# A change to a kernel

A Trainium2 kernel in Tile. Each change is traced through the code before it is run; then its result is given, and at the end why.

## The inputs

From the reference program:

~~~python
D_MODEL = 1024
BATCH = 1
SEQ = 256
DEPTH = 2
N_MIXERS = 2
N_SSM_LAYERS = (DEPTH + 1) // 2
N_ATTN_LAYERS = DEPTH // 2
SSM_WIDTH = D_MODEL
SSM_GROUP = 16
SSM_GROUPS = SSM_WIDTH // SSM_GROUP
SSM_STATE = 64
DT_MIN = 1e-3
DT_MAX = 1e-1
HEAD_DIM = 128
N_HEADS = D_MODEL // HEAD_DIM
ATTN_WIDTH = N_HEADS * HEAD_DIM
ROT_DIM = HEAD_DIM // 4
ROPE_THETA = 500000.0
MOBA_BLOCK = 256
MOBA_TOPK = 3
Q_CHUNK = 128
NORM_EPS = 1e-6
MLA_HEADS = 8
MLA_NOPE = 64
MLA_ROPE = 32
MLA_V = 64
MLA_Q_RANK = 256
MLA_KV_RANK = 128
Q_BLOCK = 128
CONV_CH = 512
CONV_WIDTH = 31
RET_HEADS = 4
RET_DK = 128
RET_DV = 256
RET_CHUNK = 128
FFN_HIDDEN = -(-8 * D_MODEL // (3 * 256)) * 256
N_BRANCH = 3
ROPE_BASE = 10000.0
EPS = 1e-6
IN_SPLITS = (MLA_Q_RANK, MLA_KV_RANK, MLA_ROPE, 2 * CONV_CH,
             RET_HEADS * RET_DK, RET_HEADS * RET_DK, RET_HEADS * RET_DV, RET_HEADS * RET_DV,
             N_BRANCH * D_MODEL)
_drawn_inputs = setup_inputs
def setup_inputs(seed=0):
    out = dict(first_inputs(seed))
    for name, value in second_inputs(seed + 1).items():
        if name != "x":
            out[name + "_2"] = value
    return out
def setup_inputs(seed=0):
    import zlib
    import numpy as np
    out = dict(_drawn_inputs(seed))
    spreads = {}
    factors = {'norm_g': 3.538,
     'ssm_a_re': 43.493,
     'ssm_b_glu': 8.0,
     'attn_q_gain': 8.0,
     'attn_k_gain': 8.0,
     'ln_ffn_post_2': 16.783,
     'mla_q_norm_2': 21.819,
     'mla_kv_norm_2': 8.0,
     'conv_ln_g_2': 22.512,
     'conv_ln_b_2': 23.856,
     'ret_gn_g_2': 27.552,
     'ln_mix_post_2': 8.0,
     'ln_ffn_pre_2': 3.658,
     'conv_b_dw_2': 8.0,
     'ret_decay_logits_2': 29.72}
    for name, (base, spread) in spreads.items():
        noise = np.random.default_rng([zlib.crc32(name.encode()), seed]).standard_normal(out[name].shape)
        drawn = base * np.exp(spread * noise) if base else spread * noise
        out[name] = __import__('jax').numpy.asarray(drawn.astype(out[name].dtype))
    for name, factor in factors.items():
        out[name] = (out[name] * factor).astype(out[name].dtype)
    return out
~~~

## The kernel

This version passes the check below. Parts that the changes do not touch are left out, as marked.

~~~python
from contextlib import ExitStack
from collections import deque
import itertools
import math
import numpy as np
import concourse.bass as bass
import concourse.tile as tile
from concourse import mybir
F32 = mybir.dt.float32
F32R = mybir.dt.float32r
I32 = mybir.dt.int32
AF = mybir.ActivationFunctionType
ALU = mybir.AluOpType
AX = mybir.AxisListType
PSUM = bass.MemoryType.PSUM
DRAM = bass.MemoryType.DRAM
EPS = 1e-6
TAPS = 3
AHEAD = 4
EARLY = 3
ORDER = "k1 z1 q0 k0 v0 z0 q1 v1".split()
RATES = [1, 1, 1, 1, 1, 1, 2, 2]
C = 512
KT = 2
TWO_PI_HI, TWO_PI_MID, TWO_PI_LO = 6.28125, 0.0019350051879882812, 3.019916050561733e-07
MAGIC = 12582912.0
def col_layout():
    off, n = {}, 0
    for name, w in (("norm_g", 16), ("mix_pre", 16), ("ffn_pre", 16), ("mcg", 6),
                    ("dw", 248), ("dwb", 8), ("cln_g", 8), ("cln_b", 8), ("b_glu", 8), ("d", 8)):
        off[name] = n
        n += w
    return off, n
def row_layout():
    off, n = {}, 0
    for name, w in (("q_gain", 128), ("k_gain", 128), ("decay", 16), ("inv_m", 16), ("inv_r", 64)):
        off[name] = n
        n += w
    return off, n
COL, NCOL = col_layout()
ROW, NROW = row_layout()
class Net:
    def __init__(self, ctx, tc, I):
        self.tc, self.nc, self.I = tc, tc.nc, I
        nc = self.nc
        pool = lambda name, bufs, **k: ctx.enter_context(tc.tile_pool(name=name, bufs=bufs, **k))
# ... lines 47 to 55 left out
        self.load_after = self.split_after = self.wi = None
        self.n = 0
    def stage(self, pages, temps, raws=0, halves=0):
        if getattr(self, "ctx0", None):
            self.ctx0.close()
        self.ctx0 = ExitStack()
        self.temps = temps
        self.wn, self.more = {}, {"raw": raws, "hi": halves, "lo": halves}
        self.bp = self.ctx0.enter_context(self.tc.tile_pool(name=self.nm("bp"), bufs=pages))
        self.sp = self.ctx0.enter_context(self.tc.tile_pool(name=self.nm("sp"), bufs=2))
    def xpage(self):
        return [self.xp.tile([128, 1024], F32, tag="x", name=self.nm("x")) for _ in range(2)]
    def nm(self, s):
        self.n += 1
        return f"{s}_{self.n}"
    def page(self, shape, name, dt=F32):
        assert int(np.prod(shape[1:])) <= 1024, shape
        return self.bp.tile(shape, dt, tag="q4", name=self.nm(name))
    def tmp(self, shape, tag, bufs=None, dt=F32):
        n = int(np.prod(shape[1:]))
        assert n <= 512, shape
        if n > 32:
            tag, bufs = "pg", self.temps
        elif n <= 8:
            tag, bufs = "t8", 32
        else:
            tag, bufs = "t32", 16
        return self.sp.tile(shape, dt, tag=tag, name=self.nm(tag), **({"bufs": bufs} if bufs else {}))
    def small(self):
        return self.sm.tile([128, C], F32, tag="sm", name=self.nm("sm"))
    def acc(self):
        return self.mm.tile([128, C], F32, tag="mm", name=self.nm("mm"))
    def pump(self):
        self.drain(self.soon)
        for _ in range(self.rate):
            if self.fill:
                self.fill.popleft()()
        for _ in range(self.rate2):
            if self.fill2:
                (self.fill2.popleft() or (lambda: None))()
    def drain(self, q):
        while q:
            q.popleft()()
# ... lines 99 to 112 left out
    def wbuf(self, tag):
        i = self.wn[tag] = self.wn.get(tag, -1) + 1
        more = self.more.get(tag, 0)
        pool, bufs = (self.wp, 4) if i % (4 + more) < 4 else (self.sp, more)
        return pool.tile([128, KT, C], F32 if tag == "raw" else F32R, tag=tag, name=self.nm(tag), bufs=bufs)
    def wtile(self, src, kn, nn, pre=True):
        if pre and self.pre:
            return self.pre.popleft()
        nc = self.nc
        raw, hi, lo = (self.wbuf(t) for t in ("raw", "hi", "lo"))
        r, h, l = raw[:, :kn, :nn], hi[:, :kn, :nn], lo[:, :kn, :nn]
        with self.tc.issue_after(self.load_after.ins) if self.load_after else ExitStack():
            nc.sync.dma_start(r, src.rearrange("(k p) n -> p k n", p=128))
        after = self.split_after
        if self.wi is not None:
            if self.wi >= EARLY:
                after = None, self.pn_split[1]
            self.wi += 1
            if self.wi == 12:
                self.wi = None
        with self.tc.issue_after(after[0].ins) if after and after[0] else ExitStack():
            nc.scalar.activation(h, r, AF.Copy)
        with self.tc.issue_after(after[1].ins) if after else ExitStack():
            self.last_lo = nc.vector.tensor_tensor(l, r, h.bitcast(F32), op=ALU.subtract)
        return hi, lo
    def mm3(self, out, xh, xl, wh, wl, first, last):
        nc = self.nc
        nc.tensor.matmul(out, xh, wh, start=first, stop=False)
        nc.tensor.matmul(out, xh, wl, start=False, stop=False)
        nc.tensor.matmul(out, xl, wh, start=False, stop=last)
    def gemm(self, xs, W, c0, ncols, evac, pts=None):
        KB = len(xs)
        pts = [self.acc(), self.acc()]
        for k0 in range(0, KB, KT):
# ... lines 147 to 157 left out
    def split(self, dh, dl, src, scale=None):
        nc = self.nc
        if scale is None:
            nc.scalar.activation(dh, src, AF.Copy)
            nc.vector.tensor_tensor(dl, src, dh.bitcast(F32), op=ALU.subtract)
        else:
            a = nc.scalar.activation(dh, src, AF.Copy if isinstance(scale, float) else AF.Identity, scale=scale)
            self.last_split = a, nc.vector.scalar_tensor_tensor(dl, src, scale, dh.bitcast(F32), op0=ALU.mult, op1=ALU.subtract)
    def transposed(self, t, row, pages, nb, gains=None, scale=None):
        nc = self.nc
        for b0 in range(0, nb, 4):
# ... lines 169 to 181 left out
    def pages(self, nb, name="xT"):
        return [(self.page([128, min(4, nb - b), 256], name + "h", F32R), self.page([128, min(4, nb - b), 256], name + "l", F32R))
                for b in range(0, nb, 4)]
    def blocks(self, pages):
        return [(h[:, b, :], l[:, b, :]) for h, l in pages for b in range(h.shape[1])]
# ... lines 187 to 205 left out
    def out_rows(self, xs, W, x, post, out=None):
        nc = self.nc
        KB = len(xs)
# ... lines 209 to 211 left out
        pts = [[self.acc(), self.acc()] for _ in range(2)]
        late = deque()
        def product(t, n, k0, kn, hi, lo):
            s = slice(t * 128, t * 128 + 128)
            for k in range(kn):
                xh, xl = xs[k0 + k]
                self.mm3(pts[t][n], xh[:, s], xl[:, s], hi[:, k, :], lo[:, k, :], k0 + k == 0, k0 + k == KB - 1)
        tiles = [(k0, n) for k0 in range(0, KB, KT) for n in range(2)]
        for i, (k0, n) in enumerate(tiles):
# ... lines 221 to 253 left out
    def rsqrt1(self, v):
        nc = self.nc
        ts, stt = nc.vector.tensor_scalar, nc.vector.scalar_tensor_tensor
        y, w, u, z, w2, r = (self.tmp([128, 1], "r1") for _ in range(6))
        ts(y.bitcast(I32), v.bitcast(I32), -0.5, 1597463007.0, op0=ALU.mult, op1=ALU.add)
        stt(w, y, v, y, op0=ALU.mult, op1=ALU.mult)
        stt(u, w, -10.0 / 3, w, op0=ALU.add, op1=ALU.mult)
        stt(z, u, 5.0, y, op0=ALU.add, op1=ALU.mult)
        stt(w2, z, v, z, op0=ALU.mult, op1=ALU.mult)
        stt(r, w2, -64.0 / 3, z, op0=ALU.add, op1=ALU.mult)
        return r
    def brow(self, src, n, tag):
        t = self.page([128, n], tag)
        self.nc.scalar.dma_start(t, src.to_broadcast([128, n]) if src.shape[0] == 1 else src)
        return t
    def consts(self):
        nc, I = self.nc, self.I
        first = self.cp.tile([128, 232], F32, name="first")
        nc.scalar.dma_start(first, I["c_first"])
        self.ident, self.g0, self.prm = first[:, :128], first[:, 128:136], first[:, 136:]
        self.col = self.cp.tile([128, NCOL], F32, name="colp")
        nc.scalar.dma_start(self.col, I["c_cols"])
    def consts2(self):
        nc, I = self.nc, self.I
        self.row = self.sp.tile([128, NROW], F32, tag="rowp", name="rowp", bufs=1)
        nc.scalar.dma_start(self.row, I["c_rows"].to_broadcast([128, NROW]))
        self.mask = self.sp.tile([128, 128], F32, tag="mask", name="mask", bufs=1)
        nc.scalar.dma_start(self.mask, I["c_mask"])
        self.rope1 = self.sp.tile([128, 2, 2, 16], F32, tag="rope1", name="rope1", bufs=1)
        nc.scalar.dma_start(self.rope1, I["c_rope1"])
    def colp(self, name, i, w):
        o = COL[name] + i * w
        return self.col[:, o:o + w]
    def rowp(self, name, w):
        o = ROW[name]
        return self.row[:, o:o + w]
    def sincos(self, out_c, out_s, ang, tag, after=None):
        nc = self.nc
        sh = list(ang.shape)
# ... lines 293 to 307 left out
    def tables2(self):
        nc, I = self.nc, self.I
        late = lambda: self.tc.issue_after(self.last_lo.ins)
        pos_i = self.sp.tile([128, 2], I32, tag="pos_i", name="pos_i", bufs=1)
        nc.scalar.dma_start(pos_i, I["positions_2"].rearrange("b (t p) -> p (b t)", p=128))
        pos = self.sp.tile([128, 2], F32, tag="pos", name="pos", bufs=1)
# ... lines 314 to 316 left out
        self.cs = self.sp.tile([128, 2, 2, 80], F32, tag="cs", name="cs", bufs=1)
# ... lines 318 to 338 left out
        self.lg = self.sp.tile([128, 16], F32, tag="lg", name="lg", bufs=1)
# ... lines 340 to 344 left out
        self.dist = self.sp.tile([128, 2, 2, 256], F32, tag="dist", name="dist", bufs=1)
# ... lines 346 to 350 left out
    def raw_tiles(self, W, c0, ncols, KB):
        return [W[k0 * 128:(k0 + KT) * 128, c0 + n0:c0 + n0 + C] for k0 in range(0, KB, KT) for n0 in range(0, ncols, C)]
    def load_raw(self):
        tag = ("raw", "hi", "lo")[self.raw_n % 3]
        self.raw_n += 1
        raw = self.wbuf(tag).bitcast(F32)
        self.nc.sync.dma_start(raw, self.todo.popleft().rearrange("(k p) n -> p k n", p=128))
        self.pre.append(raw)
    def gemm_raw(self, xs, ncols, evac, after=None):
        nc = self.nc
        pts = [self.acc() for _ in range(ncols // 256)]
        tiles = [(k0, n0) for k0 in range(0, len(xs), KT) for n0 in range(0, ncols, C)]
        def tile(k0, n0):
            def go(after=after):
                raw = self.pre.popleft()
                for b in range(4):
                    o = pts[n0 // 256 + b // 2][:, (b % 2) * 256:(b % 2) * 256 + 256]
                    for k in range(KT):
                        with self.tc.issue_after(after.ins) if after else ExitStack():
                            self.last_raw = nc.tensor.matmul(o, raw[:, k, b * 128:b * 128 + 128], xs[k0 + k], start=k0 + k == 0 and b % 2 == 0,
                                                             stop=k0 + k == len(xs) - 1, skip_group_check=True)
                if self.todo:
                    self.load_raw()
                self.pump()
                if (k0, n0) == tiles[-1]:
                    for b in range(ncols // 128):
                        evac(b, pts[b // 2][:, (b % 2) * 256:(b % 2) * 256 + 256])
            return go
        return [tile(*t) for t in tiles]
    def gemm_t(self, xs, W, c0, ncols, evac, order=None):
        KB = len(xs)
        nc = self.nc
        order = order or range(0, KB, KT)
        pts = [self.acc() for _ in range(ncols // 256)]
        for k0 in order:
            for n0 in range(0, ncols, C):
                hi, lo = self.wtile(W[k0 * 128:(k0 + KT) * 128, c0 + n0:c0 + n0 + C], KT, C)
                for b in range(4):
                    o = pts[n0 // 256 + b // 2][:, (b % 2) * 256:(b % 2) * 256 + 256]
                    for k in range(KT):
                        xh, xl = xs[k0 + k]
                        wh, wl = hi[:, k, b * 128:b * 128 + 128], lo[:, k, b * 128:b * 128 + 128]
                        first, last = k0 == order[0] and k == 0, k0 == order[-1] and k == KT - 1
                        nc.tensor.matmul(o, wh, xh, start=first and b % 2 == 0, stop=False, skip_group_check=True)
                        nc.tensor.matmul(o, wh, xl, start=False, stop=False, skip_group_check=True)
                        nc.tensor.matmul(o, wl, xh, start=False, stop=last, skip_group_check=True)
                self.pump()
        for b in range(ncols // 128):
            evac(b, pts[b // 2][:, (b % 2) * 256:(b % 2) * 256 + 256])
    def s5_params(self):
        nc = self.nc
# ... lines 402 to 404 left out
        mk = lambda n, k=1: self.sp.tile([128, k, 32], F32, tag="s5" + n, name="s5" + n, bufs=1)
# ... lines 406 to 426 left out
        pw = self.sp.tile([128, 3, 32, 5], F32, tag="s5pw", name="s5pw", bufs=1)
# ... lines 428 to 430 left out
        def neg(k, n):
            ts(pw[:, 0, :, k:k + n], pw[:, 2, :, k:k + n], -1.0, None, op0=ALU.mult)
        def times(out, a, n, re, im):
            sh = [128, 2, 32, n]
            m = [self.sp.tile(sh, F32, tag="s5m%d" % n, name=self.nm("s5m"), bufs=2) for _ in range(2)]
            tt(m[0], a[:, 1:3], re[:, None].to_broadcast(sh), op=ALU.mult)
            tt(m[1], a[:, 0:2], im[:, None].to_broadcast(sh), op=ALU.mult)
            tt(out, m[0], m[1], op=ALU.add)
        neg(1, 1)
        bc = lambda a, n: a.to_broadcast([128, 32, n])
        ts(nr, pw[:, 1, :, 1], -1.0, None, op0=ALU.add)
        for k, n in ((1, 1), (2, 2)):
            times(pw[:, 1:3, :, k + 1:k + 1 + n], pw[:, :, :, 1:1 + n], n, bc(pw[:, 1, :, k:k + 1], n), bc(pw[:, 2, :, k:k + 1], n))
            neg(k + 1, n)
        ni = pw[:, 2, :, 1]
# ... lines 446 to 452 left out
        pf = self.sp.tile([128, 2, 32, 4], F32, tag="s5pf", name="s5pf", bufs=1)
        times(pf, pw[:, :, :, 0:4], 4, bc(t1[:, 0, :, None], 4), bc(t1[:, 1, :, None], 4))
        ps = [self.sp.tile([128, 32, 4], F32, tag="s5ps", name="s5ps", bufs=2) for _ in range(2)]
        tt(ps[0], pf[:, 0], pf[:, 1], op=ALU.add)
        tt(ps[1], pw[:, 1, :, 1:5], pw[:, 2, :, 1:5], op=ALU.add)
        self.Pf, self.Pc = (pf[:, 0], pf[:, 1], ps[0]), (pw[:, 1, :, 1:5], pw[:, 2, :, 1:5], ps[1])
        self.a8 = self.sp.tile([128, 2, 64], F32, tag="s5a8", name="s5a8", bufs=1)
        self.Q = self.sp.tile([128, 3, 16, 32], F32, tag="s5Q", name="s5Q", bufs=1)
        for o in range(2):
            nc.scalar.activation(self.a8[:, o].rearrange("p (r a) -> p r a", r=2), pw[:, 1 - o:3 - o, :, 4], AF.Copy)
        nc.scalar.activation(self.Q[:, :, 0, :], pw[:, :, :, 4], AF.Copy)
        yield
    def s5_x(self, src, name):
        x = self.page([128, 2, 32, 16], name)
        self.nc.vector.tensor_tensor(x[:, 0], src[:, 1], src[:, 0], op=ALU.subtract)
        self.nc.vector.scalar_tensor_tensor(x[:, 1], src[:, 0], -1.0, src[:, 1], op0=ALU.mult, op1=ALU.subtract)
        return x
    def s5_pows(self):
        v, Q = self.nc.vector, self.Q
        for n in (1, 2, 4, 8):
            sh = [128, 2, n, 32]
            m = [self.sp.tile([128, 512], F32, tag="s5pr", name=self.nm("s5q"), bufs=2)[:, :64 * n].rearrange("p (o k a) -> p o k a", o=2, k=n)
                 for _ in range(2)]
            for i in range(2):
                for o in range(2):
                    v.tensor_tensor(m[i][:, o], Q[:, 1 - i + o, 0:n], Q[:, 1 + i, n - 1:n, :].to_broadcast([128, n, 32]), op=ALU.mult)
            v.tensor_tensor(Q[:, 1:3, n:2 * n], m[0], m[1], op=ALU.add)
            v.tensor_scalar(Q[:, 0, n:2 * n], Q[:, 2, n:2 * n], -1.0, None, op0=ALU.mult)
    def cprod(self, q, P, Z, Zx):
        s = slice(8 * q, 8 * q + 8)
        sh = [128, 8, 4, 16]
        pw = lambda a: a[:, s, :, None].to_broadcast(sh)
        zz = lambda a: a[:, s, None, :].to_broadcast(sh)
        k = [self.sp.tile(sh, F32, tag="cmv", name=self.nm("cm"), bufs=3) for _ in range(3)]
        tt = self.nc.vector.tensor_tensor
        tt(k[0], pw(P[2]), zz(Z[:, 0]), op=ALU.mult)
        tt(k[2], pw(P[1]), zz(Zx[:, 1]), op=ALU.mult)
        tt(k[1], pw(P[0]), zz(Zx[:, 0]), op=ALU.mult)
        return k
    def s5_w(self, q):
        k = self.cprod(q, self.Pf, self.bc[0], self.Bx)
        w = [self.ws[:, q, i] for i in range(2)]
        for i in range(2):
            self.nc.vector.tensor_tensor(w[i].rearrange("p a b -> p (a b)"), k[0].rearrange("p a b c -> p (a b c)"),
                                         k[2 - i].rearrange("p a b c -> p (a b c)"), op=ALU.add)
        return w
    def s5_wt(self, W, q, w, after):
        nc = self.nc
        for i in range(2):
            pt = self.small()
            with self.tc.issue_after(after.ins):
                for j in range(4):
                    nc.tensor.transpose(pt[:, j * 128:(j + 1) * 128], w[i][:, j], self.ident)
            nc.scalar.activation(W[i][q // 2][:, 4 * (q % 2):4 * (q % 2) + 4], pt.rearrange("p (j n) -> p j n", j=4), AF.Copy)
    def s5_c(self, cab, q):
        k = self.cprod(q, self.Pc, self.bc[1], self.Cx)
        s = slice(8 * (q % 2), 8 * (q % 2) + 8)
        for i in range(2):
            self.nc.scalar.activation(cab[i][q // 2][:, s, 0], self.bc[1][:, i, 8 * q:8 * q + 8], AF.Copy)
            self.last_c = self.nc.vector.tensor_tensor(cab[i][q // 2][:, s, 1:5], k[0], k[2 - i], op=ALU.add)
    def s5(self, x_in):
        nc, I = self.nc, self.I
        tt = nc.vector.tensor_tensor
        s5p = self.ctx0.enter_context(self.tc.tile_pool(name="s5p", bufs=1))
        dp = self.ctx0.enter_context(self.tc.tile_pool(name="s5d", bufs=1, space=DRAM))
        ud = dp.tile([1024, 256], F32, name="s5ud")
        kd = dp.tile([1024, 112], F32, name="s5kd")
        yd = dp.tile([1024, 256], F32, name="s5yd")
        x = self.xpage()
        for t in range(2):
            nc.sync.dma_start(x[t], x_in[t * 128:(t + 1) * 128, :])
        warm = self.sp.tile([128, 1], F32, tag="warm", name="warm", bufs=1)
        nc.gpsimd.memset(warm, 0.0)
# ... lines 526 to 528 left out
        self.todo = deque(self.raw_tiles(Win, 0, C, 8) + self.raw_tiles(Win, C, C, 8) + self.raw_tiles(Win, 2 * C, C, 8) + self.raw_tiles(Win, 3 * C, C, 8))
        self.bc = [self.page([128, 2, 32, 16], "s5bc") for _ in range(2)]
        for i in range(12):
            self.load_raw()
            if i in (0, 2):
                nc.sync.dma_start(self.bc[i // 2].rearrange("p r q c -> p (r q c)"), I["c_s5"][:, i // 2 * 1024:(i // 2 + 1) * 1024])
        hT = [self.page([128, 4, 256], "s5x") for _ in range(2)]
        xr = [self.page([128, 1024], "s5xr") for _ in range(2)]
# ... lines 537 to 546 left out
        for b in range(0, 8, 2):
            pt = self.small()
            for i in range(2):
                for t in range(2):
                    nc.tensor.transpose(pt[:, i * 256 + t * 128:i * 256 + t * 128 + 128], xr[t][:, (b + i) * 128:(b + i + 1) * 128], self.ident)
            for i in range(2):
                last = nc.scalar.activation(hT[(b + i) // 4][:, (b + i) % 4], pt[:, i * 256:(i + 1) * 256], AF.Identity, scale=g0[:, b + i:b + i + 1])
            if b == 0:
                with self.tc.issue_after(last.ins):
                    sincos()
        next(params)
        xs = [h[:, b] for h in hT for b in range(4)]
        zs = [self.xp.tile([128, 4, 256], F32, tag="x", name=self.nm("s5z")) for _ in range(2)]
        def ev_u(b, p):
            d = self.tmp([128, 4, 64], "s5u")
            nc.scalar.activation(d, p.rearrange("p (j t) -> p t j", t=4), AF.Copy)
            nc.sync.dma_start(ud[b * 128:(b + 1) * 128, :], d.rearrange("p t j -> p (t j)"))
        def ev_z(b, p):
            nc.scalar.activation(zs[b // 4][:, b % 4], p, AF.Copy)
        Bd = [self.page([128, 32, 32], "s5Bd") for _ in range(2)]
        zp = self.sp.tile([128, 48], F32, tag="s5zt", name="s5zt", bufs=1)
# ... lines 568 to 571 left out
        U = s5p.tile([128, 16, 2, 64], F32, name="s5U")
        uv = ud.rearrange("(q n c) (t j) -> q t c n j", q=2, c=16, t=4)
        nc.scalar.dma_start(kv[:, :, 0:48], zp[:, None, :].to_broadcast([128, 8, 48]))
        self.Bx = self.s5_x(self.bc[0], "s5Bx")
        self.ws = s5p.tile([128, 4 * 17 * 64], F32, tag="s5X", name="s5w")[:, :4096].rearrange("p (q i a b) -> p q i a b", q=4, i=2, a=4)
        ws = [self.s5_w(q) for q in range(4)]
        self.Cx = self.s5_x(self.bc[1], "s5Cx")
        cab = [[self.sp.tile([128, 16, 5, 16], F32, tag="s5cab", name=self.nm("s5cab"), bufs=4) for _ in range(2)] for _ in range(2)]
        for q in range(4):
            self.s5_c(cab, q)
        m16 = self.sp.tile([128, 16], F32, tag="s5m16", name="s5m16", bufs=1)
        dk = self.sp.tile([128, 8, 16], F32, tag="s5dk", name="s5dk", bufs=1)
        with self.tc.issue_after(self.last_c.ins):
            nc.vector.tensor_reduce(m16, self.ident.rearrange("p (b c) -> p c b", c=16), axis=AX.X, op=ALU.add)
            tt(dk, m16[:, None, :].to_broadcast([128, 8, 16]), self.colp("d", 0, 8)[:, :, None].to_broadcast([128, 8, 16]), op=ALU.mult)
            self.s5_pows()
        for q in range(4):
            for i in range(2):
                wv = ws[q][i].rearrange("p a (b n) -> p (a b) n", b=2)
                for g in range(2):
                    s = slice(g * 64, g * 64 + 64)
                    nc.scalar.activation(Bd[i][s, 8 * q:8 * q + 8, g * 16:g * 16 + 16], wv[s, :, 0:16], AF.Copy, scale=1.0 if i == 0 else -1.0)
        self.rate = 1
        for h in range(2):
            for go in self.gemm_raw(xs, 512, lambda b, p, h=h: ev_u(4 * h + b, p)):
                go()
            for t in range(4):
                r = h * 64 + (3 - t) * 16
                self.load_after = (nc.sync, nc.scalar)[t % 2].dma_start(U[r:r + 16].rearrange("p a g j -> p (a g) j"), uv[h, t])
        Wl = [[self.page([128, 8, 128], "s5W") for _ in range(2)] for _ in range(2)]
        for q in range(4):
            self.s5_wt(Wl, q, ws[q], self.last_raw)
        def taps():
            pt = self.small()
            for pg in range(8):
                for i in range(2):
                    for q4 in range(4):
                        pr = 2 * (4 * (pg % 4) + q4) + pg // 4
                        nc.tensor.matmul(pt[q4 * 32:q4 * 32 + 32, pg * 64:pg * 64 + 64], Bd[i][:, pr, :],
                                         cab[i][pr // 16][:, pr % 16, 0:4].rearrange("p l c -> p (l c)"),
                                         start=i == 0, stop=i == 1, skip_group_check=True, tile_position=(0, q4 * 32))
            K = self.tmp([128, 8, 64], "s5K")
            nc.scalar.activation(K, pt.rearrange("p (a n) -> p a n", a=8), AF.Copy)
            tt(K[:, :, 0:16], K[:, :, 0:16], dk, op=ALU.add)
            nc.scalar.dma_start(kv[:, :, 48:112], K)
            M = [self.page([128, 8, 2, 64], "s5M") for _ in range(2)]
            km = kd.rearrange("(q m c) n -> q c m n", q=2, c=16)
            for q in range(2):
                for t in range(4):
                    r = q * 64 + (3 - t) * 16
                    for h in range(2):
                        (nc.sync, nc.scalar)[h].dma_start(M[h][r:r + 16].rearrange("p a g n -> p (a g) n"), km[q][:, 16 * h:16 * h + 16, 48 - 16 * t:112 - 16 * t])
            return M
        X = s5p.tile([128, 4 * 17 * 64], F32, tag="s5X", name="s5X").rearrange("p (g s r a) -> p g s r a", g=4, s=17, r=2)
        nc.gpsimd.memset(X[:, 0, 0], 0.0)
        for q in range(2):
            r = slice(q * 64, q * 64 + 64)
            for h in range(2):
                for i in range(2):
                    pt = self.small()
                    for qq in range(8):
                        for g in range(2):
                            lx = nc.tensor.matmul(pt[g * 64:g * 64 + 64, qq * 64:qq * 64 + 64],
                                                  Wl[i][h][r, qq, g * 64:g * 64 + 64], U[r, 8 * h + qq, g, :],
                                                  start=True, stop=True, skip_group_check=True)
                    xo = X[:, :, 1:, i, 16 * h:16 * h + 16].rearrange("p g k (a q) -> p q a g k", q=2)[:, q]
                    nc.scalar.activation(xo, pt.rearrange("p (a g k) -> p a g k", a=8, g=4), AF.Copy, scale=1.0 if i == 0 else -1.0)
            if q == 0:
                M = taps()
        for k in range(1, 16):
            pr = self.sp.tile([128, 2, 4, 64], F32, tag="s5pr", name=self.nm("s5pr"), bufs=2)
            sh = [128, 4, 64]
            xp, xn = (X[:, :, s].rearrange("p g r a -> p g (r a)") for s in (k, k + 1))
            for o in range(2):
                tt(pr[:, o], self.a8[:, o, None, :].to_broadcast(sh), xp, op=ALU.mult)
            pv = pr.rearrange("p o g (r a) -> p r (o g) a", r=2)
            tt(pv[:, 0], pv[:, 0], pv[:, 1], op=ALU.add)
            xo = X[:, :, k + 1].rearrange("p g r a -> p r g a")
            tt(xo, pr[:, :, :, 0:32], xo, op=ALU.add)
        for g in range(1, 4):
            if g == 1:
# ... lines 653 to 655 left out
                for i in range(2):
                    tt(pr[o][:, i], self.Q[:, 1 - o + i], X[:, g, 0, i, None, :].to_broadcast([128, 16, 32]), op=ALU.mult)
            for o in range(2):
                tt(pr[o][:, 0], pr[o][:, 0], pr[o][:, 1], op=ALU.add)
                if g < 3:
                    tt(X[:, g + 1, 0, o], pr[o][:, 0, 15], X[:, g, 16, o], op=ALU.add)
            for o in range(2):
                xo = X[:, g, 1:16, o]
                ls = tt(xo, pr[o][:, 0, :15], xo, op=ALU.add)
                self.split_after = last, ls
        Y = [self.page([128, 8, 2, 64], "s5Y") for _ in range(2)]
        def inside(h):
            pts = [self.small(), self.small()]
            for d in range(2):
                for qq in range(8):
                    for q in range(2):
                        g = (q + d) % 2
                        r = slice(q * 64, q * 64 + 64)
                        nc.tensor.matmul(pts[g][r, qq * 64:qq * 64 + 64], M[h][r, qq, g, :], U[r, 8 * h + qq, g, :],
                                         start=True, stop=True, skip_group_check=True)
            for g in range(2):
                nc.scalar.activation(Y[h][:, :, g, :], pts[g].rearrange("p (q j) -> p q j", j=64), AF.Copy)
        self.fill2 += [None] * 2 + [lambda h=h: inside(h) for h in range(2)]
        zg = deque()
        for h in range(2):
            zg += self.gemm_raw(xs, 512, lambda b, p, h=h: ev_z(4 * h + b, p))
        for i in range(7):
            zg.popleft()(lx)
        self.drain(self.fill2)
        gT = self.pages(8, "s5g")
        gf = [self.page([128, 4, 4, 64], "s5gf") for _ in range(2)]
        yw = yd.rearrange("(b p) n -> p b n", p=128)
        yv = yd.rearrange("(q n c) (t j) -> q t c n j", q=2, c=16, t=4)
        for h in range(2):
            pts = [self.small(), self.small()]
            for q, qq, i, g in itertools.product(range(2), range(8), range(2), range(2)):
                pr = 2 * (8 * h + qq) + q
                r = slice(g * 64, g * 64 + 64)
                lc = nc.tensor.matmul(pts[g][q * 64:q * 64 + 64, qq * 64:qq * 64 + 64].rearrange("p (g k) -> p g k", g=4),
                                      cab[i][pr // 16][r, pr % 16, 1:5].rearrange("p l c -> p (l c)"), X[r, :, 0:16, i, pr],
                                      start=i == 0, stop=i == 1, skip_group_check=True)
            if zg:
                zg.popleft()(lc)
            if h == 0:
                order = (0, 4, 2, 6)
                Wg = I["ssm_w_glu"][0]
                for k0, n0 in list(itertools.product(order, (0, C)))[:4]:
                    self.pre.append(self.wtile(Wg[k0 * 128:(k0 + KT) * 128, n0:n0 + C], KT, C, False))
            for g in range(2):
                nc.vector.tensor_tensor(Y[h][:, :, g, :], pts[g].rearrange("p (q j) -> p q j", j=64), Y[h][:, :, g, :], op=ALU.add)
            for q in range(2):
                for t in range(4):
                    r = q * 64 + t * 16
                    nc.sync.dma_start(yv[q, t][:, 16 * h:16 * h + 16], Y[h][r:r + 16].rearrange("p a g j -> p (a g) j"))
            for b in (2 * h, 2 * h + 4):
                y = self.tmp([128, 2, 4, 64], "s5y")
                nc.sync.dma_start(y.rearrange("p b t j -> p b (t j)"), yw[:, b:b + 2])
                i = b % 4
                g = gf[b // 4][:, i:i + 2]
# ... lines 715 to 718 left out
                nat = lambda a: a[:, i:i + 2, :].rearrange("p b (j t) -> p b t j", t=4)
                lg = nc.scalar.activation(nat(gh), g, AF.Copy)
                ll = nc.vector.tensor_tensor(nat(gl), g, nat(gh).bitcast(F32), op=ALU.subtract)
        self.split_after = lg0, ll0
        mT = self.pages(8, "s5m")
        hb = self.sp.tile([128, 8], F32, tag="s5hb", name="s5hb", bufs=1)
        with self.tc.issue_after(last.ins):
            nc.vector.tensor_scalar(hb, self.colp("b_glu", 0, 8), 0.5, None, op0=ALU.mult)
        def ev_glu(b, p):
            th = self.tmp([128, 256], "s5th")
            nc.scalar.activation(th, p, AF.Tanh, bias=hb[:, b:b + 1], scale=0.5)
            m = self.tmp([128, 256], "s5mm")
            nc.vector.tensor_tensor(m.rearrange("p (j t) -> p t j", t=4), gf[b // 4][:, b % 4],
                                    zs[b // 4][:, b % 4].rearrange("p (j t) -> p t j", t=4), op=ALU.mult)
            nc.vector.scalar_tensor_tensor(m, zt[b // 4][:, b % 4], 1.0, m, op0=ALU.add, op1=ALU.mult)
            nc.vector.scalar_tensor_tensor(m, th, 1.0, m, op0=ALU.add, op1=ALU.mult)
            mh, ml = (a[:, b % 4, :] for a in mT[b // 4])
            self.split(mh, ml, m, 0.25)
        zt = [self.page([128, 4, 256], "s5zt") for _ in range(2)]
        def tanh(h):
            with self.tc.issue_after(lg.ins):
                nc.scalar.activation(zt[h], zs[h], AF.Tanh, scale=0.5)
        self.fill2 += [lambda h=h: tanh(h) for h in range(2)]
        self.gemm_t(self.blocks(gT), I["ssm_w_glu"][0], 0, 1024, ev_glu, order)
        self.load_after = self.split_after = None
        return self.out_rows(self.blocks(mT), I["ssm_w_out"][0], x, None)
    def mix(self, l, x):
        nc, I = self.nc, self.I
# ... lines 747 to 749 left out
        W = I["w_in_2"][l]
# ... lines 751 to 759 left out
        def ev_gate(n):
            def ev(t, p):
                gate[t, n] = self.tmp([128, C], "gate", 6)
                nc.scalar.activation(gate[t, n], p, AF.Tanh, scale=hf(t))
            return ev
        def ev_y(i, n):
            def ev(t, p):
                d = mg[t][:, n * C:(n + 1) * C]
                if i == 0:
                    nc.vector.scalar_tensor_tensor(d, gate[t, n], 1.0, p, op0=ALU.add, op1=ALU.mult)
                else:
                    y = self.tmp([128, C], "mg_y")
                    nc.vector.scalar_tensor_tensor(y, gate[t, n], 1.0, p, op0=ALU.add, op1=ALU.mult)
                    nc.vector.tensor_tensor(d, d, y, op=ALU.add)
                if i == 1:
                    self.soon.append(lambda: self.transposed(t, d, mT[n:n + 1], 4, None, 0.5))
            return ev
        for i in (0, 2, 1):
            for n in range(2):
                self.gemm(xs, W, 4512 + i * 1024 + n * C, C, ev_gate(n))
            self.drain(self.fill2 if i == 2 else self.fill if i == 1 else None)
            for n in range(2):
                self.gemm(self.blocks(branches[i][1]), branches[i][0], n * C, C, ev_y(i, n))
        return self.out_rows(self.blocks(mT), I["w_out_2"][l], x, I["ln_mix_post_2"][l:l + 1, :])
    def conv(self, l, xs, W, hf):
        nc = self.nc
        aT = self.sp.tile([128, 4, 286], F32, tag="aT", name=self.nm("aT"), bufs=1)
# ... lines 787 to 789 left out
        def ev_a(t, p):
            ar[t] = self.tmp([128, C], "cv_a")
            nc.scalar.activation(ar[t], p, AF.Identity, scale=hf(t))
        def ev_g(t, p):
            th = self.tmp([128, C], "cv_t")
            nc.scalar.activation(th, p, AF.Tanh, scale=hf(t))
            nc.vector.scalar_tensor_tensor(th, th, 1.0, ar[t], op0=ALU.add, op1=ALU.mult)
            def turn():
                pt = self.small()
                for b in range(4):
                    nc.tensor.transpose(pt[:, b * 128:(b + 1) * 128], th[:, b * 128:(b + 1) * 128], self.ident)
                nc.scalar.activation(aT[:, :, 15 + t * 128:143 + t * 128], pt.rearrange("p (b n) -> p b n", b=4), AF.Copy)
            turn()
        self.gemm(xs, W, 416, C, ev_a)
# ... lines 804 to 810 left out
        def tap(b, w0, w1):
            for w in range(w0, w1):
                src = aT[:, b, w:w + 256]
                sc = dw[:, b * 31 + w:b * 31 + w + 1]
                if w == 0:
                    nc.vector.tensor_scalar(cacc[:, b, :], src, sc, dwb[:, b:b + 1], op0=ALU.mult, op1=ALU.add)
                else:
                    nc.vector.scalar_tensor_tensor(cacc[:, b, :], src, sc, cacc[:, b, :], op0=ALU.mult, op1=ALU.add)
        def norm(t):
            pt = self.small()
            for b in range(4):
                nc.tensor.transpose(pt[:, b * 128:(b + 1) * 128], cacc[:, b, t * 128:t * 128 + 128], self.ident)
# ... lines 823 to 832 left out
        def silu(b2):
            hg, hb = self.tmp([128, 4], "cv_hg"), self.tmp([128, 4], "cv_hb")
            nc.vector.tensor_scalar(hg, lng, 0.5, None, op0=ALU.mult)
            nc.vector.tensor_scalar(hb, lnb, 0.5, None, op0=ALU.mult)
            pt = self.small()
            for b in range(2):
                for t in range(2):
# ... lines 840 to 871 left out
    def mla_in(self, l, xs, W, rstd):
        nc = self.nc
        cT = self.pages(3, "mcT")
        kpe = self.sp.tile([128, 2, 32], F32, tag="kpe", name=self.nm("kpe"), bufs=1)
# ... lines 876 to 897 left out
    def mla(self, l, parts):
        nc, I = self.nc, self.I
# ... lines 900 to 903 left out
        def ev_q(c0, nn):
            def ev(t, p):
                nc.scalar.activation(qr[t][:, c0:c0 + nn], p, AF.Identity, scale=qrs[:, t:t + 1])
            return ev
        def ev_kv(g):
            def ev(t, p):
                pv = p.rearrange("p (h d) -> p h d", h=4)
                k = krs[:, t:t + 1]
                nc.scalar.activation(kr[t][:, 4 * g:4 * g + 4, :64], pv[:, :, :64], AF.Identity, scale=k)
                nc.scalar.activation(vr[:, t, 4 * g:4 * g + 4, :], pv[:, :, 64:], AF.Identity, scale=k)
            return ev
# ... lines 915 to 921 left out
        scale = 96.0 ** -0.5
        rsum = self.sp.tile([128, 2, 8], F32, tag="m_sum", name=self.nm("m_sum"), bufs=1)
        po, o, pTs = {}, {}, {}
        def rows(t):
            q4 = qr[t].rearrange("p (h d) -> p h d", h=8)
            co = self.cs[:, 0, t, None, :16].to_broadcast([128, 8, 16])
            si = self.cs[:, 1, t, None, :16].to_broadcast([128, 8, 16])
            self.rope_rows(q4[:, :, 64:80], q4[:, :, 80:96], q4[:, :, 64:80], q4[:, :, 80:96], co, si, "mr")
            nc.scalar.activation(kr[t][:, :, 64:], kpe[:, t, None, :].to_broadcast([128, 8, 32]), AF.Copy)
        def turn(t, g):
            q4 = qr[t].rearrange("p (h d) -> p h d", h=8)
            for src, dst in ((kr[t], kT), (q4, qT)):
                pt = self.small()
                for h in range(4):
                    nc.tensor.transpose(pt[:96, h * 128:(h + 1) * 128], src[:, 4 * g + h, :], self.ident)
                nc.scalar.activation(dst[g][:, :, t * 128:t * 128 + 128],
                                     pt[:96].rearrange("p (h n) -> p h n", h=4), AF.Copy)
        def score(h):
            ps = self.small()
            for t in range(2):
                nc.tensor.matmul(ps[:, t * 256:(t + 1) * 256], qT[h // 4][:, h % 4, t * 128:t * 128 + 128], kT[h // 4][:, h % 4, :], start=True, stop=True)
            mx = self.tmp([128, 2], "m_mx")
            nc.vector.tensor_reduce(mx, ps.rearrange("p (t k) -> p t k", t=2), axis=AX.X, op=ALU.max)
            nc.vector.tensor_scalar(mx, mx, -scale, None, op0=ALU.mult)
            pr = self.tmp([128, 2, 256], "m_p")
            for t in range(2):
                nc.scalar.activation(pr[:, t, :], ps[:, t * 256:(t + 1) * 256], AF.Exp, bias=mx[:, t:t + 1], scale=scale,
                                     accum_out=rsum[:, t, h:h + 1])
            pTs[h] = pr
# ... lines 951 to 992 left out
    def retention(self, l, xs, W, rstd, half, gn):
        nc, I = self.nc, self.I
# ... lines 995 to 998 left out
        def ev_qk(dst, f):
            def ev(t, p):
                cr = self.sp.tile([128, 2, 64], F32, tag="rcr", name=self.nm("rcr"), bufs=2)
# ... lines 1002 to 1006 left out
                def turn():
                    pt = self.small()
                    for h in range(4):
                        nc.tensor.transpose(pt[:, h * 128:(h + 1) * 128], r[:, h, :], self.ident)
                    nc.scalar.activation(dst[:, :, t * 128:t * 128 + 128], pt.rearrange("p (h n) -> p h n", h=4), AF.Copy)
# ... lines 1012 to 1015 left out
        def ev_v(n):
            def ev(t, p):
                nc.scalar.activation(vr[t][:, n * C:(n + 1) * C], p, AF.Identity, scale=rstd[:, t:t + 1])
            return ev
        def ev_g(n):
            def ev(t, p):
                s = slice(n * C, (n + 1) * C)
                th = self.tmp([128, C], "r_th")
                nc.scalar.activation(th, p, AF.Tanh, scale=half[:, t:t + 1])
                nc.vector.scalar_tensor_tensor(gs[t][:, s], th, 1.0, p, op0=ALU.add, op1=ALU.mult)
                nc.vector.tensor_tensor(gs[t][:, s], gs[t][:, s], gn[:, s], op=ALU.mult)
            return ev
        P, pos, on, mv = {}, {}, {}, {}
        retT = self.pages(8)
        def score(h):
            o = l * 8 + h
            p = self.tmp([128, 2, 256], "r_P")
            nc.vector.tensor_scalar(p, self.dist[:, 0], self.lg[:, o:o + 1], None, op0=ALU.mult)
            nc.vector.scalar_tensor_tensor(p, self.dist[:, 1], self.lg[:, o + 4:o + 5], p, op0=ALU.mult, op1=ALU.add)
            nc.scalar.activation(p, p, AF.Exp)
            ps = self.small()
            for m in range(2):
                nc.tensor.matmul(ps[:, m * 256:(m + 1) * 256], kT[:, h, m * 128:m * 128 + 128], qT[:, h, :], start=True, stop=True)
            nc.vector.tensor_tensor(p, ps.rearrange("p (m n) -> p m n", m=2), p, op=ALU.mult)
            P[h] = p
# ... lines 1041 to 1081 left out
    def moba(self, x):
        nc, I = self.nc, self.I
        hT, rstd, half = self.prenorm(x, self.colp("norm_g", 1, 8))
        xs = self.blocks(hT)
        W = I["attn_w_in"][0]
        T = {name: [self.page([128, 4, 256], "a" + name + "T") for _ in range(2)] for name in ("q", "k")}
# ... lines 1088 to 1103 left out
                def turn():
                    pt = self.small()
                    for h in range(4):
                        nc.tensor.transpose(pt[:, h * 128:(h + 1) * 128], r[:, h], self.ident)
                    nc.scalar.activation(T[name][n][:, :, t * 128:t * 128 + 128],
                                         pt.rearrange("p (h n) -> p h n", h=4), AF.Copy)
# ... lines 1110 to 1114 left out
        on = [self.page([128, 1024], "a_o") for _ in range(2)]
        def ev_v(n):
            def ev(t, p):
                nc.scalar.activation(vr[t][:, n * C:(n + 1) * C], p, AF.Identity, scale=rstd[:, t:t + 1])
            return ev
        def ev_z(n):
            def ev(t, p):
                s = slice(n * C, (n + 1) * C)
                th = self.tmp([128, C], "r_th")
                nc.scalar.activation(th, p, AF.Tanh, scale=half[:, t:t + 1])
                nc.vector.scalar_tensor_tensor(zs[t][:, s], th, 1.0, p, op0=ALU.add, op1=ALU.mult)
            return ev
        scale = 128.0 ** -0.5
        rsum = self.sp.tile([128, 2, 8], F32, tag="m_sum", name=self.nm("a_sum"), bufs=1)
# ... lines 1129 to 1144 left out
        def turn(h):
            pt = self.small()
            for i in range(3):
                nc.tensor.transpose(pt[:, i * 128:(i + 1) * 128], pr[h][:, i], self.ident)
            pT[h] = self.tmp([128, 3, 128], "a_pT")
            nc.scalar.activation(pT[h], pt[:, :384].rearrange("p (k t) -> p k t", k=3), AF.Copy)
# ... lines 1151 to 1167 left out
        def out(n, t):
            s = slice(n * C, (n + 1) * C)
            nc.vector.tensor_tensor(on[t][:, s], on[t][:, s], zs[t][:, s], op=ALU.mult)
            self.transposed(t, on[t][:, s], oT[n:n + 1], 4)
        f = self.fill2
        oT = self.pages(8)
        def scores(n):
            h = 4 * n
            return [lambda: score(h), lambda: score(h + 1), lambda: (score(h + 2), turn(h)), lambda: (score(h + 3), turn(h + 1)),
                    lambda: turn(h + 2), lambda: turn(h + 3)]
        def after(n, fn):
            return [lambda t=t: fn(n, t) for t in range(2)]
        col = lambda i, n: i * 1024 + n * C
        wait = [(("q0", "k0"), scores(0)), (("q1", "k1"), scores(1)), (("q0", "k0", "v0"), after(0, value)), (("q0", "k0", "v0", "z0"), after(0, out)),
                (("q1", "k1", "v1"), after(1, value)), (("q1", "k1", "v1", "z1"), after(1, out))]
        done = set()
        for i, g in enumerate(ORDER):
# ... lines 1185 to 1190 left out
            done.add(g)
            for w in list(wait):
                if done.issuperset(w[0]):
                    f += w[1]
# ... lines 1195 to 1198 left out
        nc, I = self.nc, self.I
# ... lines 1200 to 1207 left out
            def ev_g(t, p, sg=sg, nn=nn):
                sg[t] = self.tmp([128, C], "ff_g", 3)
                nc.scalar.activation(sg[t][:, :nn], p, AF.Silu, scale=rstd[:, t:t + 1])
            def ev_u(t, p, sg=sg, nn=nn, nb=nb, fp=fp):
                f = self.tmp([128, C], "ff_f", 2)
                nc.vector.scalar_tensor_tensor(f[:, :nn], p, rstd[:, t:t + 1], sg[t][:, :nn], op0=ALU.mult, op1=ALU.mult)
                self.soon.append(lambda: self.transposed(t, f, fp, nb))
# ... lines 1215 to 1218 left out
def _cols(a, w):
    a = np.asarray(a).reshape(-1, w, 128)
    return a.transpose(2, 0, 1).reshape(128, -1)
# ... lines 1222 to 1248 left out
_WEIGHTS = ["norm_g", "ssm_w_in", "ssm_w_glu", "ssm_w_out", "attn_w_in", "attn_w_out", "positions_2", "ln_mix_post_2", "ln_ffn_post_2",
            "ret_gn_g_2", "w_in_2", "mla_w_uq_2", "mla_w_ukv_2", "mla_w_o_2", "conv_w_pw_2", "ret_w_o_2", "w_out_2",
            "ffn_w_gate_2", "ffn_w_up_2", "ffn_w_down_2"]
def network(ctx, tc, I, x_in, out):
    net = Net(ctx, tc, I)
    net.stage(15, 4)
    net.consts()
    x = net.s5(x_in[0])
    net.stage(20, 10, 0, 2)
    net.consts2()
    x = net.moba(x)
    for l in range(2):
        x = net.mix(l, x)
        x = net.ffn(l, x, out[0] if l else None)
    net.ctx0.close()
def kernel(**inputs):
# ... lines 1265 to 1268 left out
    arrays, I = {}, {}
    for name, a in host.items():
        a = np.ascontiguousarray(a)
        arrays["in_" + name] = a
        I[name] = nc.dram_tensor("in_" + name, a.shape, mybir.dt.from_np(a.dtype), kind="ExternalInput").ap()
    out = nc.dram_tensor("out_0", (1, 256, 1024), F32, kind="ExternalOutput").ap()
# ... lines 1275 to 1279 left out
~~~

## The check

Each version is built for the chip and then run in the instruction-level simulator with its race detector on. The run must end, and the outputs must be finite and agree with the reference within bounds. A version can fail by a data race, a semaphore race, a deadlock, NaN or inf, wrong values, a read of memory that it has not written, or a refusal by the build. The simulator fills memory that was never written with NaN and refuses most reads of bytes that still belong to an earlier tile. Tile gives a tile its slot at its first write; tiles of one tag take their slots in the order in which the code first writes them, while other ready work may be reordered; a deadlock over slots is found when the kernel is built.

## Change 1, to the kernel above

~~~diff
--- before.py
+++ after.py
@@ -504,11 +504,12 @@
                 for j in range(4):
                     nc.tensor.transpose(pt[:, j * 128:(j + 1) * 128], w[i][:, j], self.ident)
             nc.scalar.activation(W[i][q // 2][:, 4 * (q % 2):4 * (q % 2) + 4], pt.rearrange("p (j n) -> p j n", j=4), AF.Copy)
-    def s5_c(self, cab, q):
+    def s5_c(self, cab, q, after):
         k = self.cprod(q, self.Pc, self.bc[1], self.Cx)
         s = slice(8 * (q % 2), 8 * (q % 2) + 8)
         for i in range(2):
-            self.nc.scalar.activation(cab[i][q // 2][:, s, 0], self.bc[1][:, i, 8 * q:8 * q + 8], AF.Copy)
+            with self.tc.issue_after(after.ins):
+                self.nc.scalar.activation(cab[i][q // 2][:, s, 0], self.bc[1][:, i, 8 * q:8 * q + 8], AF.Copy)
             self.last_c = self.nc.vector.tensor_tensor(cab[i][q // 2][:, s, 1:5], k[0], k[2 - i], op=ALU.add)
     def s5(self, x_in):
         nc, I = self.nc, self.I
@@ -578,7 +579,7 @@
         self.Cx = self.s5_x(self.bc[1], "s5Cx")
         cab = [[self.sp.tile([128, 16, 5, 16], F32, tag="s5cab", name=self.nm("s5cab"), bufs=4) for _ in range(2)] for _ in range(2)]
         for q in range(4):
-            self.s5_c(cab, q)
+            self.s5_c(cab, q, last)
         m16 = self.sp.tile([128, 16], F32, tag="s5m16", name="s5m16", bufs=1)
         dk = self.sp.tile([128, 8, 16], F32, tag="s5dk", name="s5dk", bufs=1)
         with self.tc.issue_after(self.last_c.ins):
@@ -597,7 +598,7 @@
                 go()
             for t in range(4):
                 r = h * 64 + (3 - t) * 16
-                self.load_after = (nc.sync, nc.scalar)[t % 2].dma_start(U[r:r + 16].rearrange("p a g j -> p (a g) j"), uv[h, t])
+                self.load_after = nc.sync.dma_start(U[r:r + 16].rearrange("p a g j -> p (a g) j"), uv[h, t])
         Wl = [[self.page([128, 8, 128], "s5W") for _ in range(2)] for _ in range(2)]
         for q in range(4):
             self.s5_wt(Wl, q, ws[q], self.last_raw)
@@ -620,7 +621,7 @@
                 for t in range(4):
                     r = q * 64 + (3 - t) * 16
                     for h in range(2):
-                        (nc.sync, nc.scalar)[h].dma_start(M[h][r:r + 16].rearrange("p a g n -> p (a g) n"), km[q][:, 16 * h:16 * h + 16, 48 - 16 * t:112 - 16 * t])
+                        nc.sync.dma_start(M[h][r:r + 16].rearrange("p a g n -> p (a g) n"), km[q][:, 16 * h:16 * h + 16, 48 - 16 * t:112 - 16 * t])
             return M
         X = s5p.tile([128, 4 * 17 * 64], F32, tag="s5X", name="s5X").rearrange("p (g s r a) -> p g s r a", g=4, s=17, r=2)
         nc.gpsimd.memset(X[:, 0, 0], 0.0)
@@ -635,7 +636,7 @@
                                                   Wl[i][h][r, qq, g * 64:g * 64 + 64], U[r, 8 * h + qq, g, :],
                                                   start=True, stop=True, skip_group_check=True)
                     xo = X[:, :, 1:, i, 16 * h:16 * h + 16].rearrange("p g k (a q) -> p q a g k", q=2)[:, q]
-                    nc.scalar.activation(xo, pt.rearrange("p (a g k) -> p a g k", a=8, g=4), AF.Copy, scale=1.0 if i == 0 else -1.0)
+                    lxa = nc.scalar.activation(xo, pt.rearrange("p (a g k) -> p a g k", a=8, g=4), AF.Copy, scale=1.0 if i == 0 else -1.0)
             if q == 0:
                 M = taps()
         for k in range(1, 16):
@@ -662,19 +663,23 @@
             for o in range(2):
                 xo = X[:, g, 1:16, o]
                 ls = tt(xo, pr[o][:, 0, :15], xo, op=ALU.add)
-                self.split_after = last, ls
+                self.split_after = lxa, ls
         Y = [self.page([128, 8, 2, 64], "s5Y") for _ in range(2)]
+        yp = {}
         def inside(h):
-            pts = [self.small(), self.small()]
+            yp[h] = [self.small(), self.small()]
+            on = {}
             for d in range(2):
                 for qq in range(8):
                     for q in range(2):
                         g = (q + d) % 2
                         r = slice(q * 64, q * 64 + 64)
-                        nc.tensor.matmul(pts[g][r, qq * 64:qq * 64 + 64], M[h][r, qq, g, :], U[r, 8 * h + qq, g, :],
-                                         start=True, stop=True, skip_group_check=True)
-            for g in range(2):
-                nc.scalar.activation(Y[h][:, :, g, :], pts[g].rearrange("p (q j) -> p q j", j=64), AF.Copy)
+                        m = nc.tensor.matmul(yp[h][g][r, qq * 64:qq * 64 + 64], M[h][r, qq, g, :], U[r, 8 * h + qq, g, :],
+                                             start=True, stop=False, skip_group_check=True)
+                        if d and qq == 0:
+                            self.tc.add_manual_dep(m.ins, on[g].ins.name, mybir.DependencyInfo(mybir.DependencyClass.Sync, mybir.DependencyReason.DATA),
+                                                   reason="another row tile on this bank")
+                        on[g] = m
         self.fill2 += [None] * 2 + [lambda h=h: inside(h) for h in range(2)]
         zg = deque()
         for h in range(2):
@@ -687,22 +692,22 @@
         yw = yd.rearrange("(b p) n -> p b n", p=128)
         yv = yd.rearrange("(q n c) (t j) -> q t c n j", q=2, c=16, t=4)
         for h in range(2):
-            pts = [self.small(), self.small()]
+            pts = yp[h]
             for q, qq, i, g in itertools.product(range(2), range(8), range(2), range(2)):
                 pr = 2 * (8 * h + qq) + q
                 r = slice(g * 64, g * 64 + 64)
                 lc = nc.tensor.matmul(pts[g][q * 64:q * 64 + 64, qq * 64:qq * 64 + 64].rearrange("p (g k) -> p g k", g=4),
                                       cab[i][pr // 16][r, pr % 16, 1:5].rearrange("p l c -> p (l c)"), X[r, :, 0:16, i, pr],
-                                      start=i == 0, stop=i == 1, skip_group_check=True)
+                                      start=False, stop=i == 1, skip_group_check=True)
             if zg:
                 zg.popleft()(lc)
             if h == 0:
                 order = (0, 4, 2, 6)
                 Wg = I["ssm_w_glu"][0]
-                for k0, n0 in list(itertools.product(order, (0, C)))[:4]:
+                for k0, n0 in list(itertools.product(order, (0, C)))[:3]:
                     self.pre.append(self.wtile(Wg[k0 * 128:(k0 + KT) * 128, n0:n0 + C], KT, C, False))
             for g in range(2):
-                nc.vector.tensor_tensor(Y[h][:, :, g, :], pts[g].rearrange("p (q j) -> p q j", j=64), Y[h][:, :, g, :], op=ALU.add)
+                nc.scalar.activation(Y[h][:, :, g, :], pts[g].rearrange("p (q j) -> p q j", j=64), AF.Copy)
             for q in range(2):
                 for t in range(4):
                     r = q * 64 + t * 16
~~~

### Trace

1. The diff, hunk by hunk.
 - `s5_c` gains `after`; its two scalar copies into `cab[...][:, s, 0]` sit under `issue_after`, called with `last`.
 - The U loads and the M loads all go to `nc.sync`.
 - `lxa` names the scalar evacuation into X.
 - `self.split_after` becomes `lxa, ls`.
 - `inside(h)` keeps its PSUM tiles in `yp[h]`, drops its evacuation, uses `stop=False`, and adds a manual dependency at d=1, qq=0.
 - The later product takes `pts = yp[h]` and `start=False`.
 - The early `wtile` list shrinks from 4 to 3.
 - Y is filled by a scalar copy from `pts` instead of a vector add.

2. `s5_c` ordering. `last` is assigned by `last = nc.scalar.activation(hT[...])` in the b loop, which is printed before the `s5_c` calls. The copies under the block are scalar instructions, as is `last`, so the edge points backwards in program order. The vector add stands outside the `with`. `self.last_c` is still set at i=1. No cycle follows from these lines.

3. U and M loads on one queue. Do any readers lose a wait? U is written by eight DMAs and M by sixteen; the TensorE readers name the same tiles, and Tile derives the semaphores from tile accesses. The Trainium skill's DMA page says DMAs of one queue are not ordered by completion, but no load reads another load's destination: t=0 writes rows h*64+48 to h*64+63, and t=3 writes rows h*64 to h*64+15. The destinations are disjoint.
 `self.load_after` ends as the sync DMA of h=1, t=3. Only `wtile` uses it, and the early `wtile` calls come later in program order. Their sync loads therefore queue behind U, whose inputs are the `ev_u` stores. Those depend on `load_raw` tiles, which do not use `load_after`. That closes backwards too.

4. `lxa` and `split_after`. The last `lxa` is q=1, h=1, i=1, a scalar instruction; `ls` is the last vector add on X. The first `wtile` after them is in the carry loop at h=0, after both. Scalar splits wait for `lxa` and vector splits for `ls`, and neither needs a new weight tile.

5. Slots of `small()`. Each tile is `[128, 512]` F32, 2 KiB per partition, one bank. Now `yp[0]` and `yp[1]` hold four banks until their scalar copies. Could this block itself? Between the first `inside` and the Y copies, the printed calls are `gemm_raw` steps, whose accumulators are taken with `acc()`, `drain(self.fill2)`, and three `wtile` calls; none asks for another `small()`. `out_rows` uses four `acc()` tiles at once, so at most four banks remain for `sm` out of eight. The pool counts are in left-out lines, so an exact count cannot be formed. Four held tiles fit if `sm` has four; nothing printed shows fewer.

6. The early list. With 3, `self.pre` holds (0,0), (0,512), (4,0). `gemm_t` walks the same `order`, takes those three from `self.pre`, and loads (4,512) on its fourth trip. Sequence and tiles agree.

7. The manual dependency. At d=0 the pairs are (q=0, g=0) and (q=1, g=1). At d=1, qq=0, q=0 gives g=1, and `on[1]` is the d=0, qq=7, q=1 matmul; q=1 gives g=0, with `on[0]` the d=0, qq=7, q=0 matmul. Both names exist, and the edges point backwards. They separate writes of different row tiles to one bank.
 Does the carry product meet an inside write from the other row tile? In bank 1, q=0, inside used rows 0-63 and carry uses rows 64-127, with the same output quadrants. Carry reads X, finished by `ls` on the vector engine. A collision would need both in flight; the printed lines do not decide how far apart the two run, so it remains at most possible.

8. Accumulation bits. Does the inside sum survive until the carry adds to it? Take bank g=0, q=0, output partitions 0-63, which are quadrants 0 and 1.
 - qq=0: `start=True` writes columns 0-63. By the Trainium skill's PSUM page, a starting matmul clears the written-bits of the whole 2 KiB bank over the quadrants it writes, then sets its own columns. Set: 0-63.
 - qq=1: `start=True` again. All 512 columns on quadrants 0 and 1 are cleared; set: 64-127. The data of columns 0-63 remains, without bits.
 - qq=3: set: only 192-255.
 - qq=7: set: only 448-511.
 The q=1 half is the same on quadrants 2 and 3, and bank 1 likewise at the opposite d.

9. The carry on those bits, h=0, bank 0, q=0.
 - qq=0, i=0: `start=False` on columns 0-63, bits clear, so the output overwrites the inside sum and sets the bits. i=1 then adds to the i=0 product. The result is the carry alone.
 - qq=3: the same on 192-255.
 - qq=7: bits set, so both i=0 and i=1 add to the inside sum. Only this block is right.
 No carry matmul starts, so nothing repairs or clears anything between. The printed `gemm_raw` relies on the same bank-wide clear: only `b % 2 == 0` starts, and b=1 overwrites in the other half of the bank on cleared bits.

10. Does the old layout hide this? Before, `inside` needed no accumulation, and its evacuation ran before the carry; the carry's own `start=i == 0` and i=1 were paired per block, so clearing other blocks' bits cost nothing. The vector add supplied the sum. Now that add is gone, and `Y[h][:, :, g, :]` is a copy of `pts`. So seven of eight qq blocks, in both halves, both banks and both h, lack the term `M` times U. `M` comes from `K`, which includes `dk`, so the in-window response and the direct term vanish there. The values remain finite, because every column was written by matmuls of defined operands.

11. The scalar copy from PSUM to Y has legal memory and matching shape: `[128, 8, 64]` to `Y[h][:, :, g, :]`. Y's first write is this copy, whole per g, before the DMA reads it.

12. Weighing. The overwritten inside sums occur on every schedule and reach `yd`, then the GLU and the output through most channels. The row-tile collision of step 7 and the slot count of step 5 are only possible. The forecast is finite outputs that disagree with the reference.

Verdict before the run: it gives wrong values (chance of passing: 4 in 100).

### Result

The version failed with a data race.

~~~text
PsumBankConflict: PSUM bank conflict (core 0): PE WRITE(sm_147_919) and the earlier PE WRITE(sm_147_919) both use PSUM bank 6, partitions 0-31, and nothing orders them: the earlier instruction is PE instruction #391 and engine PE is only synchronized with PE instructions through #304. PSUM collision: two Tensor Engine matmuls from different row tiles (stationary operands at SBUF partitions 0 and 64, tiling mode 64x64) write the same PSUM bank quadrant (partitions 0-63 and 0-63) without ordering. The PE array runs different row tiles of one tiling mode concurrently; on trn2 this is NRT error 1004 (PSUM_COLLISION) at 4 or more fp32 columns per matmul and silently wrong sums at 1-2 columns.
Prior Instruction I-950 :  PE Matmult out=[dt.float32@sm_147_919_set+448:[[512, 64], [1, 64]]] in=[dt.float32@s5U_248_set+960:[[2048, 64], [1, 64]], dt.float32@s5M_113_688_set+960:[[1024, 64], [1, 64]]] start_tensor_calc=True stop_tensor_calc=False tile_size=(64, 64) tile_position=(0, 0) 
Current Instruction I-1029 :  PE Matmult out=[dt.float32@sm_147_919_set:[[512, 64], [1, 64]]] in=[dt.float32@s5X_545_set+278528:[[4352, 64], [1088, 4], [64, 16]], dt.float32@s5cab_55_289_set+81936:[[1280, 64], [1, 64]]] start_tensor_calc=False stop_tensor_calc=False tile_size=(64, 64) tile_position=(64, 0) 
~~~

## Trying a fix

Step 7's pair: I-950 (h=0, qq=7, g=1, rows 0) and I-1029 (rows 64) write bank 6, partitions 0-63; #391 follows #304. A repair needs a cross-engine wait: a scalar read of each bank. Steps 8-9's lost sums need `start` only at `qq == 0`.

~~~diff
--- before.py
+++ after.py
@@ -676,9 +676,11 @@
                         r = slice(q * 64, q * 64 + 64)
                         m = nc.tensor.matmul(yp[h][g][r, qq * 64:qq * 64 + 64], M[h][r, qq, g, :], U[r, 8 * h + qq, g, :],
-                                             start=True, stop=False, skip_group_check=True)
+                                             start=qq == 0, stop=True, skip_group_check=True)
                         if d and qq == 0:
                             self.tc.add_manual_dep(m.ins, on[g].ins.name, mybir.DependencyInfo(mybir.DependencyClass.Sync, mybir.DependencyReason.DATA),
                                                    reason="another row tile on this bank")
                         on[g] = m
+            for g in range(2):
+                nc.scalar.activation(Y[h][:, :, g, 0], yp[h][g].rearrange("p (q j) -> p q j", j=64)[:, :, 0], AF.Copy)
         self.fill2 += [None] * 2 + [lambda h=h: inside(h) for h in range(2)]
         zg = deque()
~~~

Each scalar read touches one column of every block, so it waits for the last inside write and every carry write waits for it. The columns land in Y and the final copy replaces them, so no space is added. One start per bank and half leaves all bits set for the carry to add. The remaining risk is whether accumulation after `stop=True` is accepted, or a later fault that the collision hid; both look smaller than the cure. Chance of passing: 82 in 100.

The patched version passed the check.

The run confirms the wait and the single `start` per bank half together, not each alone; the patched version was not run on a chip. It cures the fault: eight columns of each bank are read into `Y`, and the carry waits for that read. The try's "needs" is too strong: a carry in tiles of its own, as before the change, would not meet the inside writes either. `stop=True` was not tested apart from the rest. The manual dependency remains; the kernel before the change passed with the same inside writes and without it, but no printed run takes it out of the patched version.

## Why change 1 failed

The PSUM page of the Trainium skill decides the case: different row tiles of one tiling mode may not write one bank quadrant at once, and queue order does not separate them. Before the change the carry had its own `small()` tiles, and scalar copies read `inside` out before any slot reuse. Whether the two overlap on a chip is unsettled: the TensorE page has matmuls complete in program order, and the time between the two is not printed.

The trace in hindsight. Step 7 met the exact pair, "in bank 1, q=0, inside used rows 0-63 and carry uses rows 64-127", then dropped it because the lines "do not decide how far apart the two run". It assumed that a race needs a shown overlap; the check asks whether anything orders the two. The printed code showed that nothing does: `yp[h]` has no reader before the carry, and the manual dependency joins only inside matmuls. Step 12 repeated the error by ranking this as merely possible.

Step 7 also passed over that dependency's target: the writes it joins lie in different quadrants (0-63 and 64-127 of one bank), while the pair sharing quadrants had none. Its sentence "They separate writes of different row tiles to one bank" is false as well. The message has PE synchronized only through #304, and in code order that is the last matmul into X (16 + 64 + 32 + 64 + 128 printed PE instructions), before any inside matmul, so the dependency gave no completion wait.

Steps 8 to 10 found a second fault by the PSUM page's clearing rule; the first run stopped at the race before it could show. The patched version lacks it: `start=qq == 0` clears each bank half once, with the first of its eight blocks.

To carry over. When a change lets two groups of matmuls of one tiling mode write the same PSUM banks, compare the SBUF start partitions of both groups for each bank quadrant; where they differ, look for a completion wait or an explicit drain between them, since queue order is not enough. Check too that no `start` clears a bank quadrant while a sum there is still to be added to.
